# A change to a kernel

A Trainium2 kernel in raw Bass. Each change is traced through the code before it is run; then its result is given, and at the end why.

## The inputs

From the reference program:

~~~python
D_MODEL = 2048
BATCH = 1
SEQ = 256
DEPTH = 1
CHUNK = 64
Q_BLOCK = 128
MLA_HEADS = 16
QK_NOPE = 128
QK_ROPE = 64
V_HEAD = D_MODEL // MLA_HEADS
Q_LORA = 512
KV_LORA = 256
ROPE_THETA = 10000.0
CONV_CH = 1024
CONV_WIDTH = 31
MEM_LEN = 256
MEM_HEADS = 4
MEM_HEAD_DIM = D_MODEL // MEM_HEADS
D_FF = ((-(-8 * D_MODEL // 3)) + 255) // 256 * 256
N_IN = Q_LORA + KV_LORA + QK_ROPE + 2 * CONV_CH + 2 * D_MODEL
EPS = 1e-6
NEG_INF = -1e30
kernel_name = "hybrid_mla_conformer_gated_block"
_drawn_inputs = setup_inputs
def setup_inputs(seed: int = 0) -> dict:
    key = jax.random.key(seed)
    ks = jax.random.split(key, 32)
    f32 = jnp.float32
    L = DEPTH
    def w(k, shape, fan_in):
        return jax.random.normal(k, shape, f32) * (fan_in ** -0.5)
    def gain(k, shape):
        return 1.0 + 0.02 * jax.random.normal(k, shape, f32)
    def bias(k, shape):
        return 0.02 * jax.random.normal(k, shape, f32)
    x = jax.random.normal(ks[0], (BATCH, SEQ, D_MODEL), f32)
    mem = jax.random.normal(ks[1], (BATCH, MEM_LEN, D_MODEL), f32)
    offset = jax.random.randint(ks[2], (BATCH, 1), 0, 4096, dtype=jnp.int32)
    positions = (offset + jnp.arange(SEQ, dtype=jnp.int32)[None, :]).astype(jnp.int32)
    return {
        "x": x,
        "mem": mem,
        "positions": positions,
        "norm_mix": gain(ks[3], (L, D_MODEL)),
        "w_in": w(ks[4], (L, D_MODEL, N_IN), D_MODEL),
        "b_conv_in": bias(ks[5], (L, 2 * CONV_CH)),
        "norm_cq": gain(ks[6], (L, Q_LORA)),
        "w_uq": w(ks[7], (L, Q_LORA, MLA_HEADS * (QK_NOPE + QK_ROPE)), Q_LORA),
        "norm_ckv": gain(ks[8], (L, KV_LORA)),
        "w_ukv": w(ks[9], (L, KV_LORA, MLA_HEADS * (QK_NOPE + V_HEAD)), KV_LORA),
        "w_dw": w(ks[10], (L, CONV_WIDTH, CONV_CH), CONV_WIDTH),
        "b_dw": bias(ks[11], (L, CONV_CH)),
        "ln_conv_g": gain(ks[12], (L, CONV_CH)),
        "ln_conv_b": bias(ks[13], (L, CONV_CH)),
        "w_pw2": w(ks[14], (L, CONV_CH, D_MODEL), CONV_CH),
        "b_pw2": bias(ks[15], (L, D_MODEL)),
        "w_o": w(ks[16], (L, D_MODEL, D_MODEL), D_MODEL),
        "norm_cross": gain(ks[17], (L, D_MODEL)),
        "norm_mem": gain(ks[18], (L, D_MODEL)),
        "w_q_mem": w(ks[19], (L, D_MODEL, D_MODEL), D_MODEL),
        "w_kv_mem": w(ks[20], (L, D_MODEL, 2 * D_MODEL), D_MODEL),
        "w_o_mem": w(ks[21], (L, D_MODEL, D_MODEL), D_MODEL),
        "norm_ffn": gain(ks[22], (L, D_MODEL)),
        "w_gate": w(ks[23], (L, D_MODEL, D_FF), D_MODEL),
        "w_up": w(ks[24], (L, D_MODEL, D_FF), D_MODEL),
        "w_down": w(ks[25], (L, D_FF, D_MODEL), D_FF),
        "norm_final": gain(ks[26], (D_MODEL,)),
    }
def setup_inputs(seed=0):
    import zlib
    import numpy as np
    out = dict(_drawn_inputs(seed))
    spreads = {}
    factors = {'norm_mix': 6.791,
     'b_conv_in': 7.061,
     'norm_cq': 8.0,
     'norm_ckv': 8.0,
     'b_dw': 3.741,
     'ln_conv_g': 6.968,
     'ln_conv_b': 7.746,
     'b_pw2': 4.701,
     'norm_cross': 8.0,
     'norm_mem': 8.0,
     'norm_ffn': 4.021,
     'norm_final': 2.896}
    for name, (base, spread) in spreads.items():
        noise = np.random.default_rng([zlib.crc32(name.encode()), seed]).standard_normal(out[name].shape)
        drawn = base * np.exp(spread * noise) if base else spread * noise
        out[name] = __import__('jax').numpy.asarray(drawn.astype(out[name].dtype))
    for name, factor in factors.items():
        out[name] = (out[name] * factor).astype(out[name].dtype)
    return out
~~~

## The kernel

This version passes the check below. Parts that the changes do not touch are left out, as marked.

~~~python
import math
from contextlib import ExitStack
import numpy as np
import concourse.bass as bass
from concourse import mybir
F32 = mybir.dt.float32
F32R = mybir.dt.float32r
I32 = mybir.dt.int32
ACT = mybir.ActivationFunctionType
ALU = mybir.AluOpType
AX = mybir.AxisListType
ds = bass.ds
P = 128
TOK = 256
NB = TOK // P
D = 2048
DK = D // P
CH = 512
Q_LORA, KV_LORA, ROPE, NOPE, VH = 512, 256, 64, 128, 128
HEADS, PAIRS = 16, 8
CONV_CH, TAPS = 1024, 31
CT = CONV_CH // P
MEM_HEADS = 4
D_FF = 5632
FK = D_FF // P
EPS = 1e-6
MLA_SCALE = float(NOPE + ROPE) ** -0.5
MEM_SCALE = float(D // MEM_HEADS) ** -0.5
NEG = -1e30
HALF = TOK + P
UQ = 2 * (NOPE + ROPE)
RING = 4
TW = 1024
EARLY_TAPS = 20
COL_KV = Q_LORA
COL_U = Q_LORA + KV_LORA + ROPE
COL_G = COL_U + 2 * CONV_CH
T_A, T_B, T_C = 0, 16, 48
T_E, T_D, T_F = 144, 208, 224
T_G, T_H, T_I, T_J = 256, 288, 320, 496
T_END = 592
C_A, C_B, C_C, C_E, C_D, C_F, C_G, C_H, C_I, C_J = 0, 2, 6, 30, 38, 42, 46, 50, 54, 76
Q_X, Q_CQ, Q_CKV, Q_B, Q_C, Q_M0, Q_LAST, Q_M1 = 0, 4, 5, 6, 10, 17, 19, 20
Q_K, Q_D, Q_F, Q_G, Q_H, Q_I = 22, 26, 30, 34, 42, 46
H_X, H_CQ, H_CKV, H_M0, H_M1, H_D, H_F, H_G, H_H, H_I = 0, 8, 10, 11, 15, 19, 27, 35, 43, 51
S_A, S_B, S_K, S_D, S_F, S_G, S_H, S_I = 0, 2, 6, 10, 14, 18, 22, 26
Z_X, Z_CQ, Z_CKV, Z_MEM, Z_F, Z_H, Z_J = 0, 8, 10, 12, 20, 28, 36
R_X, R_CQ, R_CKV, R_MEM, R_LN, R_CROSS, R_FFN, R_FIN = range(8)
VECS = [("norm_mix", 16), ("norm_cross", 16), ("norm_mem", 16), ("norm_ffn", 16),
# ... lines 50 to 54 left out
NVEC = _n
def program(nc, x, mem, positions, norm_mix, w_in, b_conv_in, norm_cq, w_uq, norm_ckv, w_ukv, w_dw,
            b_dw, ln_conv_g, ln_conv_b, w_pw2, b_pw2, w_o, norm_cross, norm_mem, w_q_mem, w_kv_mem,
            w_o_mem, norm_ffn, w_gate, w_up, w_down, norm_final, out):
    def kview(w):
        return w.rearrange("o (k p) n -> (o p) k n", p=P)
# ... lines 61 to 69 left out
    with ctx:
        def sb(stack, name, shape, dt=F32):
            return stack.enter_context(nc.sbuf_tensor(name, shape, dt))
        def sem(name):
            return ctx.enter_context(nc.semaphore(name))
        ident = sb(ctx, "ident", [P, P])
# ... lines 76 to 81 left out
        stage = sb(ctx, "stage", [P, NB, CH])
# ... lines 83 to 93 left out
        rfac = sb(ctx, "rfac", [P, 8, NB])
# ... lines 95 to 102 left out
        xs = sb(ctx, "xs", [P, NB, D])
        raw = sb(ctx, "raw", [P, RING, TW])
        w_hi = sb(ctx, "w_hi", [P, RING, TW], F32R)
        w_lo = sb(ctx, "w_lo", [P, RING, TW], F32R)
# ... lines 107 to 127 left out
        crossT = [sb(later, f"crossT{j}", [P, DK, TOK], F32R) for j in range(2)]
# ... lines 129 to 141 left out
        actT = [sb(late, f"actT{j}", [P, FK, TOK], F32R) for j in range(2)]
        silu_g = row_bc[:, 0:NB * CH].rearrange("p (b n) -> p b n", b=NB)
        late.close()
        later.close()
        acc = ctx.enter_context(nc.psum_tensor("acc", [P, NB, CH], F32))
        tp = ctx.enter_context(nc.psum_tensor("tp", [P, 2, CH], F32))
        sc = ctx.enter_context(nc.psum_tensor("sc", [P, 2, CH], F32))
        ov = ctx.enter_context(nc.psum_tensor("ov", [P, CH], F32))
        xt = ctx.enter_context(nc.psum_tensor("xt", [P, CH], F32))
        raw_full = [sem(f"raw_full{s}") for s in range(RING)]
        hi_done = sem("hi_done")
        lo_done = sem("lo_done")
        tile_done = sem("tile_done")
        acc0_full = sem("acc0_full")
        acc_free = [sem(f"acc_free{b}") for b in range(NB)]
        stage_full = sem("stage_full")
        turned = sem("turned")
        turned_hi = sem("turned_hi")
        turned_out = [sem(f"turned_out{s}") for s in range(2)]
# ... lines 161 to 185 left out
        ln_turned, bn_step, ln_ready, ln_back, silu_ready, convT_hi, convT_lo = (sem(n) for n in
            ("ln_turned", "bn_step", "ln_ready", "ln_back", "silu_ready", "convT_hi", "convT_lo"))
        pw_step = sem("pw_step")
        memv_ready = sem("memv_ready")
        m_scores, m_max0, m_max, m_exp, m_inv = (sem(n) for n in
            ("m_scores", "m_max0", "m_max", "m_exp", "m_inv"))
        m_turned, m_out, m_pv, o_ready, o_free = (sem(n) for n in
            ("m_turned", "m_out", "m_pv", "o_ready", "o_free"))
        x_new = sem("x_new")
        silu_done = sem("silu_done")
        x_done = sem("x_done")
        table_loaded = sem("table_loaded")
        gained = sem("gained")
        y_left, y_right, y_out = sem("y_left"), sem("y_right"), sem("y_out")
        def vcol(name, k):
            return vecT[:, ds(k + ROW[name], 1)] if not isinstance(k, int) else \
                vecT[:, ROW[name] + k:ROW[name] + k + 1]
        def cols(start, n):
            return slice(start, start + n) if isinstance(start, int) else ds(start, n)
        flat = "p f b j -> p (f b j)"
        def down_tile(t):
            return (2 * t, 2) if t < 16 else (16 + t, 1) if t < 20 else (2 * t - 4, 2)
        block = ctx.enter_context(nc.Block())
        @block.sync
        def _(sp):
            def tile(base, t, src, kt, n, ahead=0):
                s = t % RING
                if ahead >= 0 and not (isinstance(base, int) and base + t < RING):
                    sp.wait_ge(lo_done, base + (t + ahead - RING + 1))
                dst = raw[:, s, 0:kt * n].rearrange("p (k n) -> p k n", k=kt)
                sp.dma_start(dst, src).then_inc(raw_full[s], 16)
            for t in range(16):
                if t < 8:
# ... lines 219 to 258 left out
            for b in range(NB):
                for c, ready, count in ((2, y_right, 2 * b + 1), (0, y_left, 2 * b + 1),
                                        (3, y_right, 2 * b + 2), (1, y_left, 2 * b + 2)):
                    at = slice(c * CH, (c + 1) * CH)
                    sp.wait_ge(ready, count)
                    sp.dma_start(out_v[:, b, at], xs[:, b, at]).then_inc(y_out, 16)
            sp.wait_ge(y_out, 128)
        @block.tensor
        def _(pe):
            mm = nc.tensor.matmul
            turn = nc.tensor.transpose
            def products(base, t, n_tiles, lhs, k0, kt, n, chunk):
                s = t % RING
                first, last = t == 0, t == n_tiles - 1
                pe.wait_ge(lo_done, base + (t + 1))
                for b in range(NB):
                    if first and not (isinstance(chunk, int) and chunk == 0):
                        pe.wait_ge(acc_free[b], chunk)
                    for k in range(kt):
                        hi = lhs[0][:, k0 + k, b * P:(b + 1) * P]
                        lo = lhs[1][:, k0 + k, b * P:(b + 1) * P]
                        whi = w_hi[:, s, k * n:(k + 1) * n]
                        wlo = w_lo[:, s, k * n:(k + 1) * n]
                        o = acc[:, b, 0:n]
                        end = last and k == kt - 1
                        mm(o, lo, whi, start=first and k == 0, stop=False)
                        mm(o, hi, wlo, start=False, stop=False)
                        ins = mm(o, hi, whi, start=False, stop=end)
                    if last and b == 0:
                        ins.then_inc(acc0_full, 1)
                ins.then_inc(tile_done, 1)
            def turn_group(q, bank, blocks):
                if not (isinstance(q, int) and q == 0):
                    pe.wait_ge(turned_out[bank], q)
                for j, src in enumerate(blocks):
                    ins = turn(tp[:, bank, j * P:(j + 1) * P], src, ident[:, :])
                ins.then_inc(turned, 1)
            def turn_stage(q, fills):
                pe.wait_ge(stage_full, fills)
                for g in range(2):
                    turn_group(q, g, [stage[:, b, (2 * g + k) * P:(2 * g + k + 1) * P]
                                      for k in range(2) for b in range(NB)])
            def operand_ready(q):
                pe.wait_ge(turned_out[0], q + 1)
                pe.wait_ge(turned_out[1], q + 1)
            pe.wait_ge(ident_made, 2)
            pe.wait_ge(mix_in, 16)
            turn(xt[:, 0:DK], vec_rows[0:DK, :], ident[0:DK, 0:DK]).then_inc(vec_turned, 1)
            def turn_x(g, q):
                turn_group(q, g % 2, [xs[:, b, (2 * g + k) * P:(2 * g + k + 1) * P]
                                      for k in range(2) for b in range(NB)])
# ... lines 310 to 312 left out
            for t in range(8):
                pe.wait_ge(turned_out[t % 2], t // 2 + 1)
                products(T_A, t, 8, mixT, 2 * t, 2, CH, C_A)
                if t + 2 < 8:
# ... lines 317 to 319 left out
            pe.wait_ge(vec_in, 16 * (len(VECS) - 1))
            turn(xt[:, P:P + NVEC], vec_rows[0:NVEC, :], ident[0:NVEC, 0:NVEC]).then_inc(vec_turned, 1)
            pe.wait_ge(wdw_in, 16)
            for j in range(CT):
                ins = turn(sc[:, 0, 32 * j:32 * j + TAPS], ln_tok[0:TAPS, 0, j * P:(j + 1) * P], ident[0:TAPS, 0:TAPS])
            ins.then_inc(wdw_turned, 1)
            for t in range(8, 16):
                pos = t - 8
                pe.wait_ge(lo_done, t + 1)
                for b in range(NB):
                    if pos == 0:
                        pe.wait_ge(acc_free[b], 1)
                    for k in range(2):
                        n = COL_U - COL_KV
# ... lines 334 to 505 left out
            def pointwise(c, first):
                for t in range(4):
                    if first and t == 0:
                        pe.wait_ge(convT_lo, 2)
                    products(c * 4 + T_D, t, 4, convT, 2 * t, 2, CH, c + C_D)
                    if t == 2 and not first:
                        turn_stage(c + (Q_D - 1), 2 * c + 2 * S_D)
# ... lines 513 to 515 left out
            def x_update(c, first, tile0, chunk0, lhs, q0, s0):
                for t in range(8):
                    products(c * 8 + tile0, t, 8, lhs, 2 * t, 2, CH, c + chunk0)
                    if t == 1 and not first:
                        turn_stage(c + (q0 - 1), 2 * c + 2 * s0)
# ... lines 521 to 575 left out
                if t % 2 == 0:
                    operand_ready(Q_G + t + 1)
                products(T_H, t, 8, oT, 2 * t, 2, CH, C_H)
                mem_attention(t, 3, Q_G + 6)
            with pe.Fori(1, 4) as c:
                x_update(c, False, T_H, C_H, oT, Q_H, S_H)
            for t in range(8):
                if t % 2 == 0:
                    operand_ready(Q_H + t // 2)
                products(T_I, t, 8, crossT, 2 * t, 2, CH, C_I)
                if t == 1:
                    turn_stage(Q_H + 3, 2 * (S_H + 4))
            for t in range(8):
                products(T_I + 8, t, 8, crossT, 2 * t, 2, CH, C_I + 1)
            with pe.Fori(1, D_FF // CH) as i:
                for t in range(8):
                    products(i * 16 + T_I, t, 8, crossT, 2 * t, 2, CH, 2 * i + C_I)
                    if t == 1:
                        turn_stage(i + (Q_I - 1), 2 * i + 2 * S_I)
                for t in range(8):
                    products(i * 16 + (T_I + 8), t, 8, crossT, 2 * t, 2, CH, 2 * i + (C_I + 1))
            def down(c, first):
                for t in range(24):
                    k, kt = down_tile(t)
                    if first and t == 22:
                        operand_ready(Q_I + 10)
                    products(c * 24 + T_J, t, 24, actT, k, kt, CH, c + C_J)
                    if first and t == 1:
                        turn_stage(Q_I + 10, 2 * (S_I + 11))
            operand_ready(Q_I + 9)
            down(0, True)
            with pe.Fori(1, 4) as c:
                down(c, False)
        @block.scalar
        def _(act):
            fn = nc.scalar.activation
            def split_hi(base, t, width=TW):
                s = t % RING
                act.wait_ge(raw_full[s], base * 4 + (16 * (t // RING) + 16))
                if not (isinstance(base, int) and base + t < RING):
                    act.wait_ge(tile_done, base + (t - RING + 1))
                fn(w_hi[:, s, 0:width], raw[:, s, 0:width], ACT.Copy).then_inc(hi_done, 1)
            def acc_full(b, chunk, last_tile):
                if b == 0:
                    act.wait_ge(acc0_full, chunk + 1)
                else:
                    act.wait_ge(tile_done, last_tile)
            def turned_hi_part(g, count, dst, gain=None, scale=1.0):
                act.wait_ge(turned, count)
                if gain is None:
                    fn(dst[0].rearrange("p k t -> p (k t)"), tp[:, g, :], ACT.Copy, scale=scale)\
                        .then_inc(turned_hi, 1)
                else:
                    for k in range(2):
                        ins = fn(dst[k], tp[:, g, k * TOK:(k + 1) * TOK], ACT.Copy, scale=gain[k])
                    ins.then_inc(turned_hi, 1)
            def sum_squares(n, norm, b, c, src, scale=None):
                if not (isinstance(n, int) and n == 0):
                    act.wait_ge(square_sum, n)
                kw = {} if scale is None else {"scale": scale}
                fn(junk[:, 0:src.shape[-1]], src, ACT.Square,
                   accum_out=sq[:, norm, b, cols(c, 1)], **kw).then_inc(square_sum, 1)
            tables = [0]
            def load_table(function):
                if tables[0]:
                    act.wait_ge(table_loaded, tables[0])
                tables[0] += 1
                fn(table_out[:, :], minus_half[:, 0:1], function).then_inc(table_loaded, 1)
            act.dma_start(vec_rows[0:DK, :], norm_mix.rearrange("o (r p) -> (o r) p", p=P)).then_inc(mix_in, 16)
            act.dma_start(pos_i[:, :], positions.rearrange("o (b p) -> p (o b)", p=P),
# ... lines 646 to 649 left out
            def x_hi(g, name, count):
                turned_hi_part(g % 2, count, [mixT[0][:, 2 * g + k, :] for k in range(2)],
                               gain=[vcol(name, 2 * g + k) for k in range(2)])
# ... lines 653 to 694 left out
            def sigmoid_turned(c, q):
                for g in range(2):
                    act.wait_ge(turned, 2 * q + g + 1)
                    for k in range(2):
                        j = 4 * c + 2 * g + k
                        ins = fn(conv[:, 2 * g + k, :], tp[:, g, k * TOK:(k + 1) * TOK], ACT.Tanh, scale=0.5,
                                 bias=half_bg[:, j:j + 1])
                    ins.then_inc(turned_out[g], 1)
# ... lines 703 to 796 left out
            def to_stage(chunk, last_tile, fills, before, norm):
                act.wait_ge(turned, before)
                for b in range(NB):
                    acc_full(b, chunk, last_tile)
                    fn(stage[:, b, :], acc[:, b, :], ACT.Copy, scale=rfac[:, norm, b:b + 1]).then_inc(stage_full, 1)
                    act.wait_ge(stage_full, fills + (b + 1))
                    act.sem_inc(acc_free[b], 1)
            def keys_out(c, q):
                for g in range(2):
                    act.wait_ge(turned, 2 * q + (g + 1))
                    fn(memKT[:, cols(c * 4 + 2 * g, 2), :].rearrange("p k t -> p (k t)"), tp[:, g, :], ACT.Copy)\
                        .then_inc(turned_out[g], 1)
            def values_out(c, chunk, last_tile):
                for b in range(NB):
                    acc_full(b, chunk, last_tile)
                    fn(memV[:, b, cols(c * CH, CH)], acc[:, b, :], ACT.Copy, scale=rfac[:, R_MEM, b:b + 1])\
                        .then_inc(acc_free[b], 1)
# ... lines 814 to 863 left out
            def merged_hi(c, q, count):
                for g in range(2):
                    turned_hi_part(g, count + (g + 1), [mixT[0][:, cols(c * 4 + 2 * g, 2), :]], scale=0.5)
            def pointwise(c, first):
                for t in range(4):
                    split_hi(c * 4 + T_D, t + 4)
                    if t == 2 and not first:
                        merged_hi(c - 1, None, 2 * c + (2 * Q_D - 2))
# ... lines 872 to 874 left out
            def new_x_hi(c, dst, gain, count):
                for g in range(2):
                    turned_hi_part(g, count + (g + 1), [dst[0][:, cols(c * 4 + (2 * g + k), 1), :]
                                                       .rearrange("p o t -> p (o t)") for k in range(2)],
                                   gain=[vcol(gain, c * 4 + (2 * g + k)) for k in range(2)])
            def x_squares(c, fills, z, norm):
                for b in range(NB):
                    act.wait_ge(stage_full, fills + (b + 1))
                    sum_squares(z + b, norm, b, c, stage[:, b, :])
            def x_update(c, first, tile0, q0, s0, z0, norm, gain):
                for t in range(8):
                    split_hi(c * 8 + tile0, t + 4)
                    if t == 1 and not first:
                        new_x_hi(c - 1, crossT, gain, 2 * c + (2 * q0 - 2))
                    if t == 7:
                        x_squares(c, 2 * c + 2 * s0, 2 * c + z0, norm)
# ... lines 891 to 898 left out
            def mem_attention(t, h, q):
                if t == 0:
                    for g in range(2):
                        act.wait_ge(turned, 2 * q + (g + 1))
                        if g == 0 and not (isinstance(h, int) and h == 0):
                            act.wait_ge(m_scores, h)
                        fn(memqT[:, 2 * g:2 * g + 2, :].rearrange("p k t -> p (k t)"), tp[:, g, :], ACT.Copy)\
                            .then_inc(turned_out[g], 1)
                if t == 1:
                    act.wait_ge(m_max, h + 1)
# ... lines 909 to 914 left out
                if t == 3:
                    act.wait_ge(m_pv, h + 1)
                    act.wait_ge(m_inv, h + 1)
                    if not (isinstance(h, int) and h == 0):
                        act.wait_ge(turned, 2 * q)
                    act.wait_ge(o_ready, 2 * h + 1)
                    fn(o_m[:, 1, :], xt[:, :], ACT.Copy, scale=rowinv[:, 1, 0:1]).then_inc(o_ready, 1)
                if t == 4:
                    for g in range(2):
# ... lines 924 to 936 left out
                    split_hi(c * 8 + T_G, t + 4)
                    mem_attention(t, c - 1, 2 * c + (Q_G - 2))
            for t in range(8):
                split_hi(T_H, t + 4)
                mem_attention(t, 3, Q_G + 6)
                if t == 7:
                    x_squares(0, 2 * S_H, Z_H, R_FFN)
            with act.Fori(1, 4) as c:
                x_update(c, False, T_H, Q_H, S_H, Z_H, R_FFN, "norm_ffn")
            def silu_out(chunk, last_tile, n):
                if not (isinstance(n, int) and n == 0):
                    act.wait_ge(stage_full, 2 * n + 2 * S_I)
                for b in range(NB):
                    acc_full(b, chunk, last_tile)
                    fn(silu_g[:, b, :], acc[:, b, :], ACT.Silu, scale=rfac[:, R_FFN, b:b + 1])\
                        .then_inc(silu_done, 1)
                    act.wait_ge(silu_done, 2 * n + (b + 1))
                    act.sem_inc(acc_free[b], 1)
            def act_hi(n, count):
                for g in range(2):
                    turned_hi_part(g, count + (g + 1), [actT[0][:, cols(n * 4 + 2 * g, 2), :]])
            for t in range(16):
                if t == 7:
                    act.wait_ge(r_ready, R_FFN + 1)
                    silu_out(C_I, T_I + 8, 0)
                split_hi(T_I, t + 4)
                if t == 1:
                    new_x_hi(3, crossT, "norm_ffn", 2 * (Q_H + 3))
                    load_table(ACT.Silu)
            with act.Fori(1, D_FF // CH) as i:
                for t in range(16):
                    if t == 7:
                        silu_out(2 * i + C_I, i * 16 + (T_I + 8), i)
                    split_hi(i * 16 + T_I, t + 4)
                    if t == 1:
                        act_hi(i - 1, 2 * i + (2 * Q_I - 2))
            def down(c, first, end):
                for t in range(24):
                    if t + 4 < 24 or not end:
                        split_hi(c * 24 + T_J, t + 4, down_tile((t + 4) % 24)[1] * CH)
                    if first and t == 1:
                        act_hi(10, 2 * (Q_I + 10))
                for b in range(NB):
                    act.wait_ge(x_done, 2 * c + (b + 1))
                    sum_squares(2 * c + (Z_J + b), R_FIN, b, c, xs[:, b, cols(c * CH, CH)])
            down(0, True, False)
            with act.Fori(1, 3) as c:
                down(c, False, False)
            down(3, False, True)
            act.wait_ge(gained, 3)
            for b in range(NB):
                act.wait_ge(r_ready, R_FIN + 1 + b)
                for c in range(2):
                    at = slice(c * CH, (c + 1) * CH)
                    fn(xs[:, b, at], xs[:, b, at], ACT.Copy, scale=rfac[:, R_FIN, b:b + 1]).then_inc(y_left, 1)
        @block.vector
        def _(dve):
            V = nc.vector
            def split_lo(base, t, width=TW):
                s = t % RING
                dve.wait_ge(hi_done, base + (t + 1))
                V.tensor_tensor(w_lo[:, s, 0:width], raw[:, s, 0:width], w_hi[:, s, 0:width].bitcast(F32),
                                ALU.subtract).then_inc(lo_done, 1)
            def acc_full(b, chunk, last_tile):
                if b == 0:
                    dve.wait_ge(acc0_full, chunk + 1)
                else:
                    dve.wait_ge(tile_done, last_tile)
            def turned_lo_part(g, count, dst, gain=None, scale=1.0):
                dve.wait_ge(turned_hi, count)
                if gain is None:
                    V.scalar_tensor_tensor(out=dst[1][0].rearrange("p k t -> p (k t)"), in0=tp[:, g, :], scalar=scale,
                                           in1=dst[0][0].rearrange("p k t -> p (k t)").bitcast(F32),
                                           op0=ALU.mult, op1=ALU.subtract).then_inc(turned_out[g], 1)
                else:
                    for k in range(2):
                        ins = V.scalar_tensor_tensor(out=dst[1][k], in0=tp[:, g, k * TOK:(k + 1) * TOK],
                                                     scalar=gain[k], in1=dst[0][k].bitcast(F32),
                                                     op0=ALU.mult, op1=ALU.subtract)
                    ins.then_inc(turned_out[g], 1)
            sums = [0]
            def mean_square(norm, n, parts, count):
                dve.wait_ge(square_sum, count)
                if parts > 1:
                    V.tensor_reduce(ssum[:, norm, :], sq[:, norm, :, 0:parts], AX.X, ALU.add).then_inc(sums_step, 1)
                    sums[0] += 1
                    dve.wait_ge(sums_step, sums[0])
                    src = ssum[:, norm, :]
                else:
                    src = sq[:, norm, :, 0:1].rearrange("p b o -> p (b o)")
                V.tensor_scalar(mean_sq[:, norm, :], src, 1.0 / n, EPS, ALU.mult, ALU.add).then_inc(ms_ready, 1)
# ... lines 1028 to 1030 left out
            def x_lo(g, name, count):
                turned_lo_part(g % 2, count, [[mixT[j][:, 2 * g + k, :] for k in range(2)] for j in range(2)],
                               gain=[vcol(name, 2 * g + k) for k in range(2)])
# ... lines 1034 to 1061 left out
            def glu_input(c, q):
                for g in range(2):
                    dve.wait_ge(turned, 2 * q + g + 1)
                    for k in range(2):
                        j = 4 * c + 2 * g + k
                        ins = V.tensor_scalar(uT[:, j, TAPS - 1:], tp[:, g, k * TOK:(k + 1) * TOK],
                                              vcol("b_conv_in", j), None, ALU.add)
                    ins.then_inc(turned_out[g], 1)
            def glu(c, q):
                dve.wait_ge(turned_out[0], q + 1)
                dve.wait_ge(turned_out[1], q + 1)
                for j in range(4 * c, 4 * c + 4):
                    ins = V.scalar_tensor_tensor(out=uT[:, j, TAPS - 1:], in0=conv[:, j - 4 * c, :], scalar=1.0,
                                                 in1=uT[:, j, TAPS - 1:], op0=ALU.add, op1=ALU.mult)
                ins.then_inc(g_ready, 1)
# ... lines 1077 to 1092 left out
            def taps(j, w0, w1, before):
                for w in range(w0, w1):
                    u = uT[:, cols(j, 1), w:w + TOK].rearrange("p o t -> p (o t)")
                    a = conv[:, cols(j, 1), :].rearrange("p o t -> p (o t)")
                    wt = wdwT[:, cols(j, 1), w:w + 1].rearrange("p o t -> p (o t)")
                    if w == 0:
                        ins = V.tensor_scalar(a, u, wt, vcol("b_dw", j), ALU.mult, ALU.add)
                    else:
                        dve.wait_ge(conv_step, before + (w - w0))
                        ins = V.scalar_tensor_tensor(out=a, in0=u, scalar=wt, in1=a, op0=ALU.mult, op1=ALU.add)
                    ins.then_inc(conv_step, 1)
# ... lines 1104 to 1159 left out
            LATE = TAPS - EARLY_TAPS
            after_c = CT * EARLY_TAPS
            def late_taps(c, t):
                order = [(half, EARLY_TAPS + w) for half in range(2) for w in range(LATE)]
                lo, hi = (min(len(order), n * 3) for n in (t, t + 1))
                for n in range(lo, hi):
                    half, w = order[n]
                    taps(c * 2 + half, w, w + 1, c * (2 * LATE) + (after_c + n))
# ... lines 1168 to 1215 left out
            def bias_added(b, c, chunk, last_tile, free):
                dve.wait_ge(turned, free)
                acc_full(b, chunk, last_tile)
                V.tensor_tensor(stage[:, b, :], acc[:, b, :], row_bc[:, cols(c * CH, CH)], ALU.add)\
                    .then_inc(acc_free[b], 1)
            def merge(c, chunk, before):
                for b in range(NB):
                    dve.wait_ge(acc_free[b], chunk + 1)
                    V.scalar_tensor_tensor(out=stage[:, b, :], in0=gates[:, b, cols(c * CH + D, CH)], scalar=1.0,
                                           in1=stage[:, b, :], op0=ALU.add, op1=ALU.mult).then_inc(pw_step, 1)
                for b in range(NB):
                    dve.wait_ge(pw_step, before + (b + 1))
                    V.tensor_tensor(stage[:, b, :], stage[:, b, :], gates[:, b, cols(c * CH, CH)], ALU.add)\
                        .then_inc(stage_full, 1)
            def merged_lo(c, count):
                for g in range(2):
                    turned_lo_part(g, count + (g + 1),
                                   [[mixT[j][:, cols(c * 4 + 2 * g, 2), :]] for j in range(2)], scale=0.5)
            dve.wait_ge(row_in, 16)
            dve.wait_ge(branch_a, PAIRS)
            def pointwise(c, first, free):
                for t in range(4):
                    split_lo(c * 4 + T_D, t + 4)
                    if t == 2:
                        for b in range(NB):
                            bias_added(b, c, c + C_D, c * 4 + (T_D + 4), free)
                if not first:
                    merged_lo(c - 1, 2 * c + (H_D - 2))
                merge(c, c + C_D, 2 * c)
# ... lines 1245 to 1247 left out
            def new_x_lo(c, gain, count):
                for g in range(2):
                    turned_lo_part(g, count + (g + 1),
                                   [[crossT[j][:, cols(c * 4 + (2 * g + k), 1), :].rearrange("p o t -> p (o t)")
                                     for k in range(2)] for j in range(2)],
                                   gain=[vcol(gain, c * 4 + (2 * g + k)) for k in range(2)])
            def new_x(b, c, chunk, last_tile, fills, free, copied=None, squared=None):
                dve.wait_ge(turned, free)
                if copied is not None:
                    dve.wait_ge(x_new, copied)
                    dve.wait_ge(square_sum, squared)
                acc_full(b, chunk, last_tile)
                V.tensor_tensor(stage[:, b, :], acc[:, b, :], xs[:, b, cols(c * CH, CH)], ALU.add)\
                    .then_inc(stage_full, 1)
                dve.wait_ge(stage_full, fills + (b + 1))
                dve.sem_inc(acc_free[b], 1)
# ... lines 1264 to 1278 left out
            def mem_attention(t, h, q):
# ... lines 1280 to 1292 left out
                if t == 2:
                    dve.wait_ge(m_turned, h + 1)
                    if not (isinstance(h, int) and h == 0):
                        dve.wait_ge(m_pv, h)
                    V.tensor_copy(probs_mT[:, :, :].rearrange("p k t -> p (k t)"), sc[:, 1, :]).then_inc(m_out, 1)
                if t == 3:
                    dve.wait_ge(m_pv, h + 1)
                    dve.wait_ge(m_inv, h + 1)
                    if not (isinstance(h, int) and h == 0):
                        dve.wait_ge(turned, 2 * q)
                    V.tensor_scalar(o_m[:, 0, :], ov[:, :], rowinv[:, 0, 0:1], None, ALU.mult).then_inc(o_ready, 1)
                if t == 4:
# ... lines 1305 to 1321 left out
                mem_attention(t, 3, Q_G + 6)
            with dve.Fori(1, 4) as c:
                for t in range(8):
                    for b in range(NB) if t == 6 else ():
                        new_x(b, c, c + C_H, c * 8 + (T_H + 8), 2 * c + 2 * S_H, 2 * c + 2 * Q_H,
                              copied=c + 4, squared=2 * c + Z_H)
                    split_lo(c * 8 + T_H, t + 4)
                    if t == 1:
                        new_x_lo(c - 1, "norm_ffn", 2 * c + (H_H - 2))
            def gated_up(b, n, chunk, last_tile, free):
                dve.wait_ge(turned, free)
                dve.wait_ge(silu_done, 2 * n + (b + 1))
                acc_full(b, chunk, last_tile)
                V.scalar_tensor_tensor(out=stage[:, b, :], in0=acc[:, b, :], scalar=rfac[:, R_FFN, b:b + 1],
                                       in1=silu_g[:, b, :], op0=ALU.mult, op1=ALU.mult).then_inc(stage_full, 1)
                dve.wait_ge(stage_full, 2 * n + (2 * S_I + b + 1))
                dve.sem_inc(acc_free[b], 1)
            def act_lo(n, count):
                for g in range(2):
                    turned_lo_part(g, count + (g + 1), [[actT[j][:, cols(n * 4 + 2 * g, 2), :]] for j in range(2)])
            for t in range(16):
                if t == 0:
                    mean_square(R_FFN, D, 4, Z_H + 8)
                if t == 14:
                    dve.wait_ge(x_new, 8)
                    dve.wait_ge(r_ready, R_FFN + 1)
                for b in range(NB) if t == 14 else ():
                    gated_up(b, 0, C_I + 1, T_I + 16, 2 * (Q_H + 4))
                split_lo(T_I, t + 4)
                if t == 1:
                    new_x_lo(3, "norm_ffn", H_H + 6)
            with dve.Fori(1, D_FF // CH) as i:
                for t in range(16):
                    for b in range(NB) if t == 14 else ():
                        gated_up(b, i, 2 * i + (C_I + 1), i * 16 + (T_I + 16), 2 * i + 2 * Q_I)
                    split_lo(i * 16 + T_I, t + 4)
                    if t == 1:
                        act_lo(i - 1, 2 * i + (H_I - 2))
            def down(c, first, end):
                for t in range(24):
                    for b in range(NB) if t == 22 else ():
                        acc_full(b, c + C_J, c * 24 + (T_J + 24))
                        V.tensor_tensor(xs[:, b, cols(c * CH, CH)], acc[:, b, :], xs[:, b, cols(c * CH, CH)],
                                        ALU.add).then_inc(x_done, 1)
                        dve.wait_ge(x_done, 2 * c + (b + 1))
                        dve.sem_inc(acc_free[b], 1)
                    if t + 4 < 24 or not end:
                        split_lo(c * 24 + T_J, t + 4, down_tile((t + 4) % 24)[1] * CH)
                    if first and t == 1:
                        act_lo(10, H_I + 20)
            down(0, True, False)
            with dve.Fori(1, 3) as c:
                down(c, False, False)
            down(3, False, True)
            for b in range(NB):
                dve.wait_ge(square_sum, Z_J + 7 + b)
                V.tensor_reduce(ssum[:, R_FIN, b:b + 1], sq[:, R_FIN, b, :], AX.X, ALU.add).then_inc(sums_step, 1)
                sums[0] += 1
                dve.wait_ge(sums_step, sums[0])
# ... lines 1381 to 1391 left out
        def _(gp):
            G = nc.gpsimd
            G.memset(ident[:, :], 0.0).then_inc(ident_made, 1)
            gp.wait_ge(ident_made, 1)
            G.affine_select(out=ident[:, :], in_=ident[:, :], compare_op=ALU.not_equal, fill=1.0, base=0,
# ... lines 1397 to 1406 left out
            def step(ins):
                steps[0] += 1
                ins.then_inc(trig_step, 1)
                gp.wait_ge(trig_step, steps[0])
# ... lines 1411 to 1442 left out
            def row_factor(norm):
                gp.wait_ge(ms_ready, norm + 1)
                G.tensor_tensor(rfac[:, norm, :], mean_sq[:, norm, :], minus_half[:, :], ALU.pow).then_inc(r_ready, 1)
            def rope(src, dst, heads, wait, before, done):
                def tab(f):
                    return trig[:, f, :, None, :].broadcast_to([P, NB, heads, 32])
                a1, a2 = (rope_a[:, :, 0:heads, 32 * k:32 * k + 32] for k in range(2))
                b1, b2 = (rope_b[:, :, 0:heads, 32 * k:32 * k + 32] for k in range(2))
                G.tensor_tensor(a1, src[0], tab(1), ALU.mult)
                G.tensor_tensor(a2, src[0], tab(0), ALU.mult)
                G.tensor_tensor(b1, src[1], tab(0), ALU.mult)
                G.tensor_tensor(b2, src[1], tab(1), ALU.mult).then_inc(wait, 1)
                gp.wait_ge(wait, before + 1)
                G.tensor_tensor(dst[0], a1, b1, ALU.subtract)
                return G.tensor_tensor(dst[1], a2, b2, ALU.add)
# ... lines 1458 to 1461 left out
            def load_memory(c):
                gp.dma_start(xs[:, :, c * CH:(c + 1) * CH], mem_v[:, :, c * CH:(c + 1) * CH]).then_inc(mem_in, 16)
# ... lines 1464 to 1479 left out
            def query_rope(p, first):
                gp.wait_ge(q_ready, 2 * p + 2)
                if not first:
                    gp.wait_ge(qr_turned, p)
                q = [q_tok[:, :, :, NOPE + 32 * k:NOPE + 32 * k + 32] for k in range(2)]
                rope(q, [qr_tok[:, :, :, 32 * k:32 * k + 32] for k in range(2)], 2, rope_step, p, None)\
                    .then_inc(rope_ready, 1)
# ... lines 1487 to 1514 left out
INV_FREQ = [float(f) for f in
            np.float32(1) / np.float32(10000) ** (np.arange(0, ROPE, 2, dtype=np.float32) / np.float32(ROPE))]
_INS = ["x", "mem", "positions", "norm_mix", "w_in", "b_conv_in", "norm_cq", "w_uq", "norm_ckv", "w_ukv",
        "w_dw", "b_dw", "ln_conv_g", "ln_conv_b", "w_pw2", "b_pw2", "w_o", "norm_cross", "norm_mem",
        "w_q_mem", "w_kv_mem", "w_o_mem", "norm_ffn", "w_gate", "w_up", "w_down", "norm_final"]
def kernel(**inputs):
# ... lines 1521 to 1526 left out
    for name in _INS:
        a = _np.ascontiguousarray(inputs[name])
        arrays[f"in_{name}_dram"] = a
        args.append(nc.dram_tensor(f"in_{name}_dram", a.shape, _mybir.dt.from_np(a.dtype), kind="ExternalInput").ap())
    args.append(nc.dram_tensor("out_0_dram", (1, TOK, D), F32, kind="ExternalOutput").ap())
# ... lines 1532 to 1535 left out
~~~

## The check

Each version is built for the chip and then run in the instruction-level simulator with its race detector on. The run must end, and the outputs must be finite and agree with the reference within bounds. A version can fail by a data race, a semaphore race, a deadlock, NaN or inf, wrong values, a read of memory that it has not written, or a refusal by the build. The simulator fills memory that was never written with NaN and refuses most reads of bytes that still belong to an earlier tile.

## Change 1, to the kernel above

~~~diff
--- before.py
+++ after.py
@@ -192,7 +192,7 @@
         m_turned, m_out, m_pv, o_ready, o_free = (sem(n) for n in
             ("m_turned", "m_out", "m_pv", "o_ready", "o_free"))
         x_new = sem("x_new")
-        silu_done = sem("silu_done")
+        silu_done, half_out = sem("silu_done"), sem("half_out")
         x_done = sem("x_done")
         table_loaded = sem("table_loaded")
         gained = sem("gained")
@@ -287,6 +287,36 @@
                     if last and b == 0:
                         ins.then_inc(acc0_full, 1)
                 ins.then_inc(tile_done, 1)
+            def half_products(base, t, n_tiles, lhs, k0, kt, chunk):
+                s = t % RING
+                first, last = t == 0, t == n_tiles - 1
+                pe.wait_ge(lo_done, base + (t + 1))
+                for b in range(NB):
+                    if first:
+                        pe.wait_ge(acc_free[b], chunk)
+                    for k in range(kt):
+                        hi, lo = lhs[0][:, k0 + k, b * P:(b + 1) * P], lhs[1][:, k0 + k, b * P:(b + 1) * P]
+                        whi, wlo = w_hi[:, s, k * CH:(k + 1) * CH], w_lo[:, s, k * CH:(k + 1) * CH]
+                        for n, (a, w) in enumerate(((lo, whi), (hi, wlo), (hi, whi))):
+                            for bank, rows in ((acc, slice(0, 64)), (sc, slice(64, P))):
+                                ins = mm(bank[:, b, :], a[rows, :], w[rows, :], start=first and k == 0 and n == 0,
+                                         stop=last and k == kt - 1 and n == 2)
+                    if last and b == 0:
+                        ins.then_inc(acc0_full, 1)
+                ins.then_inc(tile_done, 1)
+            def turn_stage_halves(q, fills):
+                pe.wait_ge(stage_full, fills)
+                pe.wait_ge(turned_out[0], q)
+                pe.wait_ge(turned_out[1], q)
+                for g in range(2):
+                    for k in range(2):
+                        for b in range(NB):
+                            at = g * TOK + (2 * k + b) * 64
+                            for r in range(2):
+                                rows = slice(64 * r, 64 * r + 64)
+                                ins = turn(tp[:, r, at:at + 64],
+                                           stage[rows, b, (2 * g + k) * P:(2 * g + k + 1) * P], ident[rows, rows])
+                    ins.then_inc(turned, 1)
             def turn_group(q, bank, blocks):
                 if not (isinstance(q, int) and q == 0):
                     pe.wait_ge(turned_out[bank], q)
@@ -582,26 +612,26 @@
             for t in range(8):
                 if t % 2 == 0:
                     operand_ready(Q_H + t // 2)
-                products(T_I, t, 8, crossT, 2 * t, 2, CH, C_I)
+                half_products(T_I, t, 8, crossT, 2 * t, 2, C_I)
                 if t == 1:
                     turn_stage(Q_H + 3, 2 * (S_H + 4))
             for t in range(8):
-                products(T_I + 8, t, 8, crossT, 2 * t, 2, CH, C_I + 1)
+                half_products(T_I + 8, t, 8, crossT, 2 * t, 2, C_I + 1)
             with pe.Fori(1, D_FF // CH) as i:
                 for t in range(8):
-                    products(i * 16 + T_I, t, 8, crossT, 2 * t, 2, CH, 2 * i + C_I)
+                    half_products(i * 16 + T_I, t, 8, crossT, 2 * t, 2, 2 * i + C_I)
                     if t == 1:
-                        turn_stage(i + (Q_I - 1), 2 * i + 2 * S_I)
-                for t in range(8):
-                    products(i * 16 + (T_I + 8), t, 8, crossT, 2 * t, 2, CH, 2 * i + (C_I + 1))
+                        turn_stage_halves(i + (Q_I - 1), 2 * i + 2 * S_I)
+                for t in range(8):
+                    half_products(i * 16 + (T_I + 8), t, 8, crossT, 2 * t, 2, 2 * i + (C_I + 1))
             def down(c, first):
                 for t in range(24):
                     k, kt = down_tile(t)
                     if first and t == 22:
                         operand_ready(Q_I + 10)
-                    products(c * 24 + T_J, t, 24, actT, k, kt, CH, c + C_J)
+                    half_products(c * 24 + T_J, t, 24, actT, k, kt, c + C_J)
                     if first and t == 1:
-                        turn_stage(Q_I + 10, 2 * (S_I + 11))
+                        turn_stage_halves(Q_I + 10, 2 * (S_I + 11))
             operand_ready(Q_I + 9)
             down(0, True)
             with pe.Fori(1, 4) as c:
@@ -943,31 +973,45 @@
                     x_squares(0, 2 * S_H, Z_H, R_FFN)
             with act.Fori(1, 4) as c:
                 x_update(c, False, T_H, Q_H, S_H, Z_H, R_FFN, "norm_ffn")
-            def silu_out(chunk, last_tile, n):
-                if not (isinstance(n, int) and n == 0):
-                    act.wait_ge(stage_full, 2 * n + 2 * S_I)
+            def half_copy(dst, chunk, last_tile):
                 for b in range(NB):
                     acc_full(b, chunk, last_tile)
-                    fn(silu_g[:, b, :], acc[:, b, :], ACT.Silu, scale=rfac[:, R_FFN, b:b + 1])\
+                    fn(dst[:, b, :], sc[:, b, :], ACT.Copy).then_inc(half_out, 1)
+            def silu_out(chunk):
+                for b in range(NB):
+                    act.wait_ge(acc_free[b], chunk + 1)
+                    fn(silu_g[:, b, :], silu_g[:, b, :], ACT.Silu, scale=rfac[:, R_FFN, b:b + 1])\
                         .then_inc(silu_done, 1)
-                    act.wait_ge(silu_done, 2 * n + (b + 1))
-                    act.sem_inc(acc_free[b], 1)
             def act_hi(n, count):
                 for g in range(2):
-                    turned_hi_part(g, count + (g + 1), [actT[0][:, cols(n * 4 + 2 * g, 2), :]])
+                    act.wait_ge(turned, count + (g + 1))
+                    fn(actT[0][:, cols(n * 4 + 2 * g, 2), :].rearrange("p k (b r i) -> p (k b) r i", b=NB, r=2),
+                       tp[:, :, g * TOK:(g + 1) * TOK].rearrange("p r (m i) -> p m r i", i=64), ACT.Copy)\
+                        .then_inc(turned_hi, 1)
             for t in range(16):
                 if t == 7:
+                    half_copy(silu_g, C_I, T_I + 8)
+                if t == 15:
+                    act.wait_ge(turned, 2 * (Q_H + 4))
+                    half_copy(stage, C_I + 1, T_I + 16)
+                split_hi(T_I, t + 4)
+                if t == 7:
                     act.wait_ge(r_ready, R_FFN + 1)
-                    silu_out(C_I, T_I + 8, 0)
-                split_hi(T_I, t + 4)
+                    silu_out(C_I)
                 if t == 1:
                     new_x_hi(3, crossT, "norm_ffn", 2 * (Q_H + 3))
                     load_table(ACT.Silu)
             with act.Fori(1, D_FF // CH) as i:
                 for t in range(16):
                     if t == 7:
-                        silu_out(2 * i + C_I, i * 16 + (T_I + 8), i)
+                        act.wait_ge(stage_full, 2 * i + 2 * S_I)
+                        half_copy(silu_g, 2 * i + C_I, i * 16 + (T_I + 8))
+                    if t == 15:
+                        act.wait_ge(turned, 2 * i + 2 * Q_I)
+                        half_copy(stage, 2 * i + (C_I + 1), i * 16 + (T_I + 16))
                     split_hi(i * 16 + T_I, t + 4)
+                    if t == 7:
+                        silu_out(2 * i + C_I)
                     if t == 1:
                         act_hi(i - 1, 2 * i + (2 * Q_I - 2))
             def down(c, first, end):
@@ -976,6 +1020,11 @@
                         split_hi(c * 24 + T_J, t + 4, down_tile((t + 4) % 24)[1] * CH)
                     if first and t == 1:
                         act_hi(10, 2 * (Q_I + 10))
+                    if t == 23:
+                        if first:
+                            act.wait_ge(turned, 2 * (Q_I + 11))
+                        act.wait_ge(x_done, 2 * c)
+                        half_copy(stage, c + C_J, c * 24 + (T_J + 24))
                 for b in range(NB):
                     act.wait_ge(x_done, 2 * c + (b + 1))
                     sum_squares(2 * c + (Z_J + b), R_FIN, b, c, xs[:, b, cols(c * CH, CH)])
@@ -1328,43 +1377,59 @@
                     split_lo(c * 8 + T_H, t + 4)
                     if t == 1:
                         new_x_lo(c - 1, "norm_ffn", 2 * c + (H_H - 2))
-            def gated_up(b, n, chunk, last_tile, free):
-                dve.wait_ge(turned, free)
+            def gated_up(b, n):
+                dve.wait_ge(half_out, 4 * n + (b + 3))
+                V.tensor_tensor(stage[:, b, :], acc[:, b, :], stage[:, b, :], ALU.add).then_inc(acc_free[b], 1)
+            def gated(b, n, chunk):
+                dve.wait_ge(acc_free[b], chunk + 1)
                 dve.wait_ge(silu_done, 2 * n + (b + 1))
-                acc_full(b, chunk, last_tile)
-                V.scalar_tensor_tensor(out=stage[:, b, :], in0=acc[:, b, :], scalar=rfac[:, R_FFN, b:b + 1],
+                V.scalar_tensor_tensor(out=stage[:, b, :], in0=stage[:, b, :], scalar=rfac[:, R_FFN, b:b + 1],
                                        in1=silu_g[:, b, :], op0=ALU.mult, op1=ALU.mult).then_inc(stage_full, 1)
-                dve.wait_ge(stage_full, 2 * n + (2 * S_I + b + 1))
-                dve.sem_inc(acc_free[b], 1)
+            def gate_sum(b, n):
+                dve.wait_ge(half_out, 4 * n + (b + 1))
+                V.tensor_tensor(silu_g[:, b, :], acc[:, b, :], silu_g[:, b, :], ALU.add).then_inc(acc_free[b], 1)
             def act_lo(n, count):
                 for g in range(2):
-                    turned_lo_part(g, count + (g + 1), [[actT[j][:, cols(n * 4 + 2 * g, 2), :]] for j in range(2)])
+                    dve.wait_ge(turned_hi, count + (g + 1))
+                    lo, hi = (actT[j][:, cols(n * 4 + 2 * g, 2), :].rearrange("p k (b r i) -> p (k b) r i", b=NB, r=2)
+                              for j in (1, 0))
+                    V.tensor_tensor(lo, tp[:, :, g * TOK:(g + 1) * TOK].rearrange("p r (m i) -> p m r i", i=64),
+                                    hi.bitcast(F32), ALU.subtract).then_inc(turned_out[g], 1)
             for t in range(16):
                 if t == 0:
                     mean_square(R_FFN, D, 4, Z_H + 8)
                 if t == 14:
                     dve.wait_ge(x_new, 8)
                     dve.wait_ge(r_ready, R_FFN + 1)
+                for b in range(NB) if t == 6 else ():
+                    gate_sum(b, 0)
                 for b in range(NB) if t == 14 else ():
-                    gated_up(b, 0, C_I + 1, T_I + 16, 2 * (Q_H + 4))
+                    gated_up(b, 0)
                 split_lo(T_I, t + 4)
+                for b in range(NB) if t == 14 else ():
+                    gated(b, 0, C_I + 1)
                 if t == 1:
                     new_x_lo(3, "norm_ffn", H_H + 6)
             with dve.Fori(1, D_FF // CH) as i:
                 for t in range(16):
+                    for b in range(NB) if t == 6 else ():
+                        gate_sum(b, i)
                     for b in range(NB) if t == 14 else ():
-                        gated_up(b, i, 2 * i + (C_I + 1), i * 16 + (T_I + 16), 2 * i + 2 * Q_I)
+                        gated_up(b, i)
                     split_lo(i * 16 + T_I, t + 4)
+                    for b in range(NB) if t == 14 else ():
+                        gated(b, i, 2 * i + (C_I + 1))
                     if t == 1:
                         act_lo(i - 1, 2 * i + (H_I - 2))
             def down(c, first, end):
                 for t in range(24):
                     for b in range(NB) if t == 22 else ():
                         acc_full(b, c + C_J, c * 24 + (T_J + 24))
-                        V.tensor_tensor(xs[:, b, cols(c * CH, CH)], acc[:, b, :], xs[:, b, cols(c * CH, CH)],
+                        dve.wait_ge(half_out, 2 * c + (4 * (D_FF // CH) + b + 1))
+                        V.tensor_tensor(stage[:, b, :], acc[:, b, :], stage[:, b, :], ALU.add).then_inc(acc_free[b], 1)
+                        dve.wait_ge(acc_free[b], c + (C_J + 1))
+                        V.tensor_tensor(xs[:, b, cols(c * CH, CH)], stage[:, b, :], xs[:, b, cols(c * CH, CH)],
                                         ALU.add).then_inc(x_done, 1)
-                        dve.wait_ge(x_done, 2 * c + (b + 1))
-                        dve.sem_inc(acc_free[b], 1)
                     if t + 4 < 24 or not end:
                         split_lo(c * 24 + T_J, t + 4, down_tile((t + 4) % 24)[1] * CH)
                     if first and t == 1:
~~~

### Trace

1. The hunks in order.
 - Semaphore `half_out` is added.
 - PE gains `half_products`, which splits contraction rows 0-63 into `acc` and 64-127 into `sc`. It also gains `turn_stage_halves`, which sends stage rows 0-63 to tp bank 0 and rows 64-127 to tp bank 1.
 - The PE gate, up and down loops use both. The turns inside the i loop and the first down chunk use the halves form.
 - ACT gains `half_copy` (sc to `silu_g` or `stage`). `silu_out` becomes in place, `act_hi` reads both tp banks, and the calls move to t=7, 15 and 23.
 - DVE has `gate_sum`, `gated_up`, `gated`, a new `act_lo` and a two-step down update.

2. Do row tiles meet in one bank in `half_products`? `for bank, rows in ((acc, slice(0, 64)), (sc, slice(64, P)))` sends rows 0-63 only to acc[b] and rows 64-127 only to sc[b]. Each of the four is one 2 KiB bank. The Trainium skill's PSUM page forbids two row tiles in one bank at once, and this keeps them apart. `start` is true only in the first tile, for k==0, n==0 in each bank, so each bank's group opens once: six matmuls per bank per b and tile at kt=2. Operands start at partitions 0 and 64, which are legal row positions. Legal.

3. Does `acc0_full` on the sc matmul also cover the preceding acc matmul? The tensor-engine page of the Trainium skill says matmuls complete in program order, row tiles included. Covered.

4. `half_out` counts. Each i gives 2 for gate and 2 for up. For i=0, gate_sum waits 1,2 and gated_up 3,4; for i=5, 21,22 and 23,24; for i=10, 41,42 and 43,44. Down c=0 waits 45,46; c=3 waits 51,52. All match ACT's order.

5. `acc_free[b]` counts. gate_sum brings it to C_I+2i+1 and gated_up to C_I+2i+2. At i=0 these are 55 and 56; at i=10, 75 and 76=C_J. Down c=3 brings it to 80. PE waits for `chunk`. sc[b] is free too, because the DVE add that increments acc_free first waited for `half_out`. Closed.

6. Is there a cycle at gate or up? DVE t=6 waits for ACT's t=7 copy. ACT first needs split_hi up to tile 10, hence tile_done 7, and acc_full needs lo_done 8, which DVE t=3 gives. At up, DVE t=14 waits for ACT t=15, whose bank b=1 needs tile_done 16, hence lo_done 16 from DVE t=11. ACT's t=14 split of tile 18 needs tile_done 15. No cycle.

7. Down: ACT's t=23 copy follows its split_hi of tile 27, which needs tile_done 24 and a raw load gated on lo_done 24. DVE t=19 supplied that one. DVE waits at t=22 without blocking it. For c=0, `act.wait_ge(x_done, 2 * c)` waits for 0, which is satisfied. The tile order inside the loads is left out in part; what is printed in `tile` closes this.

8. Is `stage` free when ACT copies into it? For up i, `act.wait_ge(turned, 2 * i + 2 * Q_I)`: i=1 waits 94, and the turns of q=46 end at turned 94. Down c=0 waits 2*57=114, the end of q=56. Later c rely on x_done 2c, incremented by the DVE add that read stage. At i=0, ACT waits 92 but has no `x_new` wait, while DVE waits for x_new 8. ACT did wait for r_ready R_FFN+1 at t=7, which GpSimd issues. Whether the x_new work precedes that in GpSimd's order lies in left-out lines, so this stays open.

9. `silu_g`: the ACT copy waits stage_full 2i+2*S_I, so gated(i-1) has read it. gate_sum waits half_out, silu_out waits acc_free, and gated waits silu_done. Each hand-off has a wait.

10. Layout of the turned halves. PE writes tp[:, r, g*256+(2k+b)*64 ...+64]. ACT reads `"p r (m i) -> p m r i"` with m=2k+b. The destination is token b*128+r*64+i of k. For k=1, b=0, r=1 the source is column 128 of bank 1 and the destination is tokens 64-127 of k=1. Values agree. DVE's generator `for j in (1, 0)` gives lo=actT[1], hi=actT[0], which is right.

11. Who touches tp banks between the two g passes? PE at g=0 writes columns 0-255 of both banks and does `ins.then_inc(turned, 1)`, then at once writes columns 256-511 of both banks. There is no wait inside `for g in range(2)`; the only turned_out waits come before it. At i=1, PE runs q=46. After g=0, turned is 93.

12. ACT at i=1 calls act_hi(0, 92): `act.wait_ge(turned, count + (g + 1))` passes at 93, and it reads `tp[:, :, g * TOK:(g + 1) * TOK]` with g=0, both banks on all 128 partitions. PE's eight g=1 transposes into the same two banks need nothing from ACT. Could some other wait order them? The PE side has only the `stage_full` wait and the `turned_out` waits at q, met before g=0. ACT's preceding split_hi at t=1 waits for an earlier tile. Nothing orders the g=0 read after the g=1 turns.

13. Do disjoint columns help? The PSUM page of the Trainium skill says a collision is judged by bank and quadrant, at any address, and that a TensorE write against a ScalarE read raises the error. The previous `turn_group` put g in its own bank, so ACT read bank 0 while PE wrote bank 1. The change loses that separation.

14. A second instance: DVE act_lo waits `turned_hi` for g=0 and reads both banks. ACT's g=1 read of the same banks waits only for `turned`. The same page counts read against read by two engines as a collision. This recurs for every i and in the first down chunk.

15. Weighing: arithmetic, counts, layout and progress hold. The first fault met is at i=1, the g=0 ACT read of tp against PE's g=1 transposes, with the ACT and DVE reads of tp next. The x_new question at i=0 is weaker and unseen. The forecast is an unordered PSUM bank conflict. The remaining doubt is whether the detector counts disjoint columns of one bank as a conflict.

Verdict before the run: it fails with a data race (chance of passing: 27 in 100).

### Result

The version failed with a data race.

~~~text
PsumBankConflict: PSUM bank conflict (core 0): Activation READ(tp) and the earlier PE WRITE(tp) both use PSUM bank 2, partitions 0-31, and nothing orders them: the earlier instruction is PE instruction #4839 and engine Activation is only synchronized with PE instructions through #4832.
Prior Instruction I-4572 :  PE Matmult out=[dt.float32@tp_set+448:[[1024, 128], [1, 64]]] in=[dt.float32@ident_set:[[128, 64], [1, 64]], dt.float32@stage_set+896:[[1024, 64], [1, 128]]] start_tensor_calc=True stop_tensor_calc=True is_transpose=True tile_size=(64, 128) tile_position=(0, 0) 
Current Instruction I-7798 : ACT Activation out=[dt.float32r@actT0_set:R[Activation_tmp_7796][[11264, 128], [1, 512]]] in=[dt.float32@tp_set:[[1024, 128], [64, 4], [512, 2], [1, 64]], 0, 1, 0] func=ActivationFunctionType.Copy  update:S[turned_hi]++1
~~~

## Trying a fix

Steps 11 and 12 found this: PE #4832 ends g=0, and #4839, writing `tp_set+448`, is the seventh g=1 transpose, unordered with the ACT read. Both groups must finish before ACT reads; step 14's ACT and DVE overlap needs both `turned_hi` increments first.

~~~diff
--- before.py
+++ after.py
@@ -984,6 +984,6 @@
                         .then_inc(silu_done, 1)
             def act_hi(n, count):
+                act.wait_ge(turned, count + 2)
                 for g in range(2):
-                    act.wait_ge(turned, count + (g + 1))
                     fn(actT[0][:, cols(n * 4 + 2 * g, 2), :].rearrange("p k (b r i) -> p (k b) r i", b=NB, r=2),
                        tp[:, :, g * TOK:(g + 1) * TOK].rearrange("p r (m i) -> p m r i", i=64), ACT.Copy)\
@@ -1390,6 +1390,6 @@
                 V.tensor_tensor(silu_g[:, b, :], acc[:, b, :], silu_g[:, b, :], ALU.add).then_inc(acc_free[b], 1)
             def act_lo(n, count):
+                dve.wait_ge(turned_hi, count + 2)
                 for g in range(2):
-                    dve.wait_ge(turned_hi, count + (g + 1))
                     lo, hi = (actT[j][:, cols(n * 4 + 2 * g, 2), :].rearrange("p k (b r i) -> p (k b) r i", b=NB, r=2)
                               for j in (1, 0))
~~~

ACT now reads `tp` after all sixteen transposes, and DVE reads it after both ACT copies; PE's next turns already wait for both `turned_out` semaphores. At i=1 the waits are `turned` 94 and `turned_hi` 53, both reached without help from the waiting engine, so no cycle appears. The same holds in the first down chunk. The remaining risk is a fault later in the gate, up or down hand-offs that the stopped run never reached. Chance of passing: 86 in 100.

The patched version passed the check.

The run confirms that both waits together leave nothing that the check reports, down chunks included; the patched version was not run on a chip. The patch cures the fault and keeps the halves layout. It gives up ACT's g=0 copy alongside PE's g=1 turns, and DVE's g=0 subtract alongside ACT's g=1 copy. The `act_lo` hunk was not tested alone.

## Why change 1 failed

The deciding rule is the PSUM page's, and the message applies it: access by two engines to one bank and quadrant must be ordered, whatever the columns. Before the change `turn_group` put each g in its own bank behind `turned_out[bank]`. A run on a chip can go wrong by this too: the page measured overlapping TensorE-write and ScalarE-read as `PSUM_COLLISION`, with colliding reads returning wrong data. This kernel was not run on a chip.

The trace in hindsight. The forecast was right. Steps 11 to 13 decided it and hold. The message answers the last doubt in step 15: the check counts disjoint columns of one bank as a conflict. Recounts agree: `half_out` 1 to 44, then 45 to 52; `acc_free` 55 to 80; `turned` 93, 94 and 114.
The second fault, in step 14, DVE's g=0 read against ACT's g=1 read, is real by the page but was never reported; the patched version orders it by waiting for both `turned_hi` increments. Step 8's `x_new` doubt rested on left-out lines; the patched version keeps that code, and the check raises no objection. Step 7 leaned partly on left-out load lines.

To carry over. When a change re-lays PSUM data so that one step's output spans banks that used to separate successive steps, recheck each semaphore hand-off by bank and quadrant: a reader released after the first part must not share a bank and quadrant with later accesses by another engine that nothing orders after it, even in disjoint columns.
